# A change to a kernel

A Trainium2 kernel in raw Bass. Each change is traced through the code before it is run; then its result is given, and at the end why.

## The inputs

From the reference program:

~~~python
D_MODEL = 1024
BATCH = 1
SEQ = 1024
DEPTH = 1
N_MEM = 256
D_MIX = D_MODEL
RET_WIDTH = D_MIX // 2
RET_HEADS = 4
RET_HEAD_DIM = RET_WIDTH // RET_HEADS
POOL_WIDTH = D_MIX - RET_WIDTH
POOL_WINDOWS = (2, 4, 8, 16)
POOL_GROUP = POOL_WIDTH // len(POOL_WINDOWS)
IN_COLS = 4 * RET_WIDTH + POOL_WIDTH
CHUNK = 128
ROPE_BASE = 10000.0
XA_HEADS = 4
XA_HEAD_DIM = D_MODEL // XA_HEADS
D_FF = ((8 * D_MODEL // 3 + 255) // 256) * 256
CONV_WIDTH = 3
EPS = 1e-6
DEPTH_2 = 2
N_A_LAYERS = DEPTH_2 // 2
N_B_LAYERS = DEPTH_2 - N_A_LAYERS
HEAD_DIM = 128
GDN_HEADS = D_MODEL // HEAD_DIM
GDN_DK = HEAD_DIM
GDN_DV = HEAD_DIM
GDN_WIDTH = GDN_HEADS * HEAD_DIM
CONV_K = 4
CHUNK_2 = 64
FOX_HEADS = D_MODEL // HEAD_DIM
FOX_WIDTH = FOX_HEADS * HEAD_DIM
Q_BLOCK = 128
_drawn_inputs = setup_inputs
def setup_inputs(seed=0):
    out = dict(first_inputs(seed))
    for name, value in second_inputs(seed + 1).items():
        if name != "x":
            out[name + "_2"] = value
    return out
def setup_inputs(seed=0):
    import zlib
    import numpy as np
    out = dict(_drawn_inputs(seed))
    spreads = {}
    factors = {'ret_gn_g': 5.262,
     'xa_norm_g': 8.0,
     'mem_norm_g': 8.0,
     'ffn_norm_g': 3.037,
     'ffn_conv_b': 6.038,
     'kv_k_norm_2': 3.038,
     'fox_q_norm_2': 4.098}
    for name, (base, spread) in spreads.items():
        noise = np.random.default_rng([zlib.crc32(name.encode()), seed]).standard_normal(out[name].shape)
        drawn = base * np.exp(spread * noise) if base else spread * noise
        out[name] = __import__('jax').numpy.asarray(drawn.astype(out[name].dtype))
    for name, factor in factors.items():
        out[name] = (out[name] * factor).astype(out[name].dtype)
    return out
~~~

## The kernel

This version passes the check below. Parts that the changes do not touch are left out, as marked.

~~~python
import math
from contextlib import ExitStack
import numpy as np
import concourse.bass as bass
from concourse import mybir
F32 = mybir.dt.float32
F32R = mybir.dt.float32r
I32 = mybir.dt.int32
ALU = mybir.AluOpType
ACT = mybir.ActivationFunctionType
AX_X = mybir.AxisListType.X
P = 128
S = 1024
D = 1024
KT = D // P
HALF = 512
NB = S // P
EPS = 1e-6
N_MEM = 256
RET_HEADS, RET_DH = 4, 128
# ... lines 21 to 26 left out
GDN_HEADS, GDN_DK = 8, 128
FOX_HEADS, FOX_D = 8, 128
# ... lines 29 to 41 left out
T_GDN = T_FF + 2 * PAIRS + 2 * FF_STEPS
# ... lines 43 to 57 left out
    at = {slab: i for i, slab in enumerate(order + [(m, KT - 1) for m in FINAL])}
# ... lines 59 to 102 left out
N_AB = 2 * GDN_HEADS
N_SMALL = N_AB + FOX_HEADS
# ... lines 105 to 123 left out
def build(nc, w_stream, x_t, mem_t, positions, vecs, rows, small_w, pool_w, consts, x_spill, c_rows, out):
    ctx = ExitStack()
    with ctx:
        def sb(name, shape, dt=F32):
            return ctx.enter_context(nc.sbuf_tensor(name, shape, dt))
        def sem(name):
            return ctx.enter_context(nc.semaphore(name))
        raw = [sb(f"w_raw{i}", [P, KT, P]) for i in range(2)]
        whi = [sb(f"w_hi{i}", [P, KT, P], F32R) for i in range(2)]
        wlo = [sb(f"w_lo{i}", [P, KT, P], F32R) for i in range(2)]
        const = sb("const", [P, CONST_COLS])
        vec = sb("vec", [P, VEC_COLS])
# ... lines 136 to 143 stand in the diff
        rn = sb("rstd_cols", [P, 8 * NB])
        state = sb("state", [P, P])
        rhs_r = sb("rhs_r", [P, P])
        v_new = sb("v_new", [P, P])
        eps, unit_col = sb("eps", [P, 1]), sb("unit_col", [P, 1])
        both_g = sb("both_g", [P, KT])
        sum_w = sb("sum_w", [P, KT, 2])
        hhi = sb("h_hi", [P, KT, S], F32R)
        hlo = sb("h_lo", [P, KT, S], F32R)
        xres = sb("xres", [P, KT, S])
        H = sb("head", [P, 4, S])
        N = sb("norm", [P, 4, S])
# ... lines 156 to 167 left out
        X = xres[:, :, :].rearrange("p k s -> p (k s)")
        Nf = N[:, :, :].rearrange("p k s -> p (k s)")
        def X4(i):
            return X[:, i * S:(i + 1) * S]
        GP0, GP1 = X[:, 0:S + 3], X[:, S + 3:2 * (S + 3)]
        G0 = 2 * (S + 3)
        AT, MT, TI, TT, V_RAW = [X[:, G0 + i * S:G0 + (i + 1) * S] for i in range(5)]
        XB = X[:, G0 + 5 * S:G0 + 5 * S + HALF]
# ... lines 176 to 180 left out
        pool_flat = poolw[0:N_BLK, :, :].rearrange("p a c -> p (a c)")
        B_T, B_W = pool_flat[:, 0:SQ], pool_flat[:, SQ:2 * SQ]
# ... lines 183 to 189 stand in the diff
        def diagonal(plane):
            return plane.rearrange("(b x) -> b x", x=BLK * (P + 1))[:, 0:BLK * P].rearrange("b (r c) -> b r c", c=P)[:, :, 0:BLK]
# ... lines 192 to 196 left out
        V_FEAT, V_TOK, K_TOK, P_TOK, STATES = [X4(i) for i in range(5)]
        SWAPPED = (X4(5), X4(6))
        W_POOL = PAD + S
        POOL_U, POOL_B = [X[:, 5 * S + i * W_POOL:5 * S + (i + 1) * W_POOL] for i in range(2)]
        POOL_C, POOLED = Nf[:, 0:W_POOL], Nf[:, W_POOL:W_POOL + S]
# ... lines 202 to 204 left out
        pa, pb = ps[0][:, :], ps[1][:, :]
# ... lines 206 to 210 left out
        def chunks(ap):
            return ap.rearrange("p (n c) -> p n c", c=P)
# ... lines 213 to 216 left out
        ident, ones, triu = cn("ident"), cn("ones"), cn("triu")
# ... lines 218 to 223 left out
        small_step, small_split = sem("small_step"), sem("small_split")
# ... lines 225 to 248 left out
        gates_mm, gates_out, gates_e, gates_ready = sem("gates_mm"), sem("gates_out"), sem("gates_e"), sem("gates_ready")
        cum_mm, gc_out, gc_diff, gc_ready = sem("cum_mm"), sem("gc_out"), sem("gc_diff"), sem("gc_ready")
        gd_conv, gd_silu, gd_sq, gd_ss, gd_root = (sem("gd_conv"), sem("gd_silu"), sem("gd_sq"), sem("gd_ss"),
                                                   sem("gd_root"))
        g_out, rows_moved = sem("g_out"), sem("rows_moved")
        zeroed, planes_zero = sem("zeroed"), sem("planes_zero")
        rows_in, gd_diff, gd_exp, gd_causal = sem("rows_in"), sem("gd_diff"), sem("gd_exp"), sem("gd_causal")
        n1_in, gd_growth, gd_qg = sem("n1_in"), sem("gd_growth"), sem("gd_qg")
# ... lines 257 to 274 left out
        RET, GDN, FOX = RET_HEADS, GDN_HEADS, FOX_HEADS
        NMIX, NMEM, NXA, NFF, NFIN, NGDN, NGP, NFOX, NFP = range(9)
# ... lines 277 to 286 left out
        SQ_FIN, SQ_FOX, SQ_FP = KT * NFIN, KT * NFOX, KT * (NFP + 1)
# ... lines 288 to 303 left out
        FO_MM, FO_ADDED = PART + KT - 1, PART
        def fo_units(lo, hi):
# ... lines 306 to 312 stand in the diff
            return gp[f % 2][:, half(1 - c)] if c or f < KT - 2 else N[:, f % 2, half(c)]
        def parts_done(order, lo, hi):
# ... lines 315 to 323 left out
        GDN_TILE = (1, 0, 2, 3)
# ... lines 325 to 328 left out
        def _(sp):
            sp.dma_start(raw[0][:, :, :], w_stream[0]).then_inc(w_loaded[0], 16)
            for k in range(KT):
                if k == 1:
                    sp.dma_start(raw[1][:, :, :], w_stream[1]).then_inc(w_loaded[1], 16)
                sp.dma_start(xres[:, k, :], x_t[k]).then_inc(x_loaded[k], 16)
            def load_pair(i):
                for t in range(2):
                    sp.wait_ge(w_split, 2 * i + t - 1)
                    sp.dma_start(raw[t][:, :, :], w_stream[2 * i + t]).then_inc(w_loaded[t], 16)
            with sp.Fori(1, T_GDN // 2) as i:
                load_pair(i)
            def g_row(h):
                return rows_of(g_rows, h)
            for n in range(T_FOX - T_GDN):
                t, src = T_GDN + n, T_GDN + n
                if t < T_GO:
                    src = T_GDN + n // 4 * 4 + GDN_TILE[n % 4]
                sp.wait_ge(w_split, t - 1)
                sp.dma_start(raw[t % 2][:, :, :], w_stream[src]).then_inc(w_loaded[t % 2], 16)
                if n == 3:
                    sp.wait_ge(zeroed, 1)
                    sp.dma_start(whole(t_plane), chunks(TI)).then_inc(planes_zero, 16)
# ... lines 352 to 367 stand in the diff
                    sp.dma_start(B_MT[:, 0:SQ].rearrange("p (r c) -> p r c", c=BLK), diagonal(mt_plane)).then_inc(diag_in, 16)
                if n == 5 or (n % 4 == 2 and 0 < h < GDN):
                    sp.wait_ge(diag_inv, h + 1)
                    sp.dma_start(diagonal(t_plane), B_T.rearrange("p (r c) -> p r c", c=BLK)).then_inc(t_out, 16)
                    sp.dma_start(diagonal(tt_plane), B_TT[:, 0:SQ].rearrange("p (r c) -> p r c", c=BLK)).then_inc(tt_out, 16)
                    sp.wait_ge(gd_attn, h + 1)
                    sp.wait_ge(t_out, 16 * (h + 1))
                    sp.dma_start(chunks(TI), whole(t_plane)).then_inc(ti_in, 16)
                    if h:
                        sp.wait_ge(ch_vn_mm, NB * h)
                    sp.wait_ge(tt_out, 16 * (h + 1))
                    sp.dma_start(chunks(TT), whole(tt_plane)).then_inc(tt_in, 16)
                if n == 4 * GDN + 6:
                    sp.wait_ge(ch_s_mm, NB * GDN)
                    sp.wait_ge(spilled, 16 * KT)
                    for k in range(KT):
                        sp.dma_start(xres[:, k, :], x_spill[k]).then_inc(x_loaded[k], 16)
            with sp.Fori(T_FOX // 2, T_FO // 2) as i:
                load_pair(i)
            for n, runs in enumerate(FO_PIECES):
                t = T_FO + n
                sp.wait_ge(w_split, t - 1)
                for e, i, width in runs:
                    sp.dma_start(raw[t % 2][:, e:e + width, :],
                                 w_stream[T_FO + i // KT][:, i % KT:i % KT + width, :]).then_inc(w_loaded[t % 2], 16)
            for k in range(KT):
                sp.wait_ge(tile_added, 3 * KT + k + 1)
                sp.dma_start(out[k][:, half(0)], xres[:, k, half(0)]).then_inc(stored, 16)
        @block.gpsimd
        def _(pool):
# ... lines 398 to 401 left out
            def split_slot(t, s, turn, into=None):
# ... lines 403 to 406 left out
                nc.gpsimd.tensor_tensor(wlo[d][:, :, :], raw[s][:, :, :], whi[d][:, :, :].bitcast(F32),
                                        ALU.subtract).then_inc(w_split, 1)
# ... lines 409 to 411 left out
            pool.dma_start(H[:, 3, :].bitcast(I32), positions.broadcast_to([P, S])).then_inc(pos_loaded, 16)
            for dst, src in ((const[:, :], consts), (row[:, :], rows.broadcast_to([P, N_SMALL])),
                             (small_raw[:, :, :], small_w), (poolw[:, :, :], pool_w)):
                pool.dma_start(dst, src).then_inc(const_loaded, 16)
            pool.wait_ge(vec_loaded, 16)
            pool.wait_ge(const_loaded, 64)
            fcols = small_raw[:, :, N_AB:N_SMALL]
# ... lines 419 to 428 stand in the diff
                    split_slot(2 * i + s, s, i + 1)
            with pool.Fori(1, T_WOUT // 2) as i:
# ... lines 431 to 440 left out
            def fox_slot(i, j):
# ... lines 442 to 450 left out
                nc.gpsimd.tensor_tensor(wlo[s][:, :, :], raw[s][:, :, :], whi[s][:, :, :].bitcast(F32),
                                        ALU.subtract).then_inc(w_split, 1)
            def add_y():
                for k in range(KT):
                    pool.wait_ge(post_scaled, k + 1)
                    nc.gpsimd.tensor_tensor(xres[:, k, :], xres[:, k, :], yt[:, k, :], ALU.add).then_inc(tile_added, 1)
# ... lines 457 to 467 left out
            for k in range(OUT_POOL):
                pool.wait_ge(post_scaled, 2 * KT + k + 1)
                nc.gpsimd.tensor_tensor(xres[:, k, half(1)], xres[:, k, half(1)], yt[:, k, half(1)],
                                        ALU.add).then_inc(out_ready, 1)
        @block.tensor
        def _(pe):
            mm = nc.tensor.matmul
            def dot3(dst, w_hi, w_lo, a_hi, a_lo, first, last):
                mm(dst, w_hi, a_hi, start=first, stop=False)
                mm(dst, w_hi, a_lo, start=False, stop=False)
                return mm(dst, w_lo, a_hi, start=False, stop=last)
# ... lines 479 to 600 left out
            def norm_sum(j, width=S):
                pe.wait_ge(sq_added, KT * (j + 1))
                src = N[:, 2, :] if j != NMEM else H[:, 1, 0:N_MEM]
# ... lines 604 to 801 left out
            gemm_pair(T_FF, hhi, hlo, HFF, ff_start)
            for q in range(2, 4):
                pe.wait_ge(tile_out, EV_FF + q - 1)
                gemm_tile(T_FF + q, q % 2, hhi, hlo, S)
# ... lines 806 to 810 left out
            with pe.Fori(1, FF_STEPS // 2) as r:
                for b in range(2):
# ... lines 813 to 824 stand in the diff
                    last = nc.tensor.transpose(pb[:, n * w:(n + 1) * w], ck(src[0:w, :], n), ident[0:w, 0:w])
                last.then_inc(done, 1)
            def gdn_start(s):
                if 1 <= s <= SUM_PE:
# ... lines 829 to 833 left out
                    for n in range(NB):
                        mm(pa[:, 2 * n:2 * n + 2], ck(N[:, k, :], n), sum_w[:, k, :], start=(k == n == 0), stop=False)
                if s == 7:
                    pe.wait_ge(sq_added, SQ_FIN + 2 * KT)
                    for n in range(NB):
                        for j in range(2):
                            last = mm(pa[:, 2 * n + j:2 * n + j + 1], ck(ACC[j], n), ones[:, 0:1], start=False, stop=(n == NB - 1 and j == 1))
# ... lines 841 to 844 left out
                if s == 14:
                    narrow(0, N_AB, gates_mm)
# ... lines 847 to 860 stand in the diff
            def gdn_chunk(g, n, step):
                u, k = NB * g + n, H[:, g % 2, :]
                if step == 0 and n:
                    pe.wait_ge(ch_s, u)
                    mm(pa[:, 0:P], ck(k, n), state[:, :], start=True, stop=True).then_inc(ch_ks, 1)
                if step == 1:
                    pe.wait_ge(ch_r, u + 1)
                    mm(pa[:, HALF:HALF + P], ck(TT, n), rhs_r[:, :], start=True, stop=True).then_inc(ch_vn_mm, 1)
                    if n:
                        mm(ck(pb, n), state[:, :], ck(N[:, 1, :], n), start=True, stop=False)
                if step == 2:
                    pe.wait_ge(ch_vn, u + 1)
                    mm(ck(pb, n), v_new[:, :], ck(AT, n), start=(n == 0), stop=True)
                    mm(pa[:, P:2 * P], ck(N[:, 2, :], n), v_new[:, :], start=True, stop=True).then_inc(ch_s_mm, 1)
            def gdn_front(h, s):
                k, q = H[:, h % 2, :], yt[:, h, :]
                at = front_at(h)
                if s == key_sums_at(h):
                    pe.wait_ge(gd_sq, 2 * h + 1)
                    if h == 0:
                        pe.wait_ge(gates_out, 1)
# ... lines 882 to 987 left out
            for w in range(GDN + 1):
                among = gdn_among(w)
                if w < GDN:
                    for j in range(4):
                        t = T_GDN + 4 * w + j
                        pe.wait_ge(tile_out, EV_GDN + 4 * w + j - 1)
                        gemm_tile(t, t % 2, hhi, hlo, S, HGDN if w == j == 0 else None, among, 16 * j)
# ... lines 995 to 1002 left out
            pe.wait_ge(norm_rstd, S_GP + 1)
# ... lines 1004 to 1014 stand in the diff
                if s == 41:
                    pe.wait_ge(norm_rstd, S_FOX + 1)
                    pe.wait_ge(gates_out, F_OUT + 2)
                    spread(pb, R_H).then_inc(norm_wide, 1)
                if s == 44:
                    pe.wait_ge(wide_out, 4)
                    pe.wait_ge(gates_ready, F_READY + 1)
                    mm(pb[:, 0:64], triu, tiny[:, 11, :], start=True, stop=True)
# ... lines 1023 to 1029 stand in the diff
                else:
                    pe.wait_ge(fx_qk, g + 1)
                for c in range(0, (q + 1) * P, HALF):
                    w = min(HALF, (q + 1) * P - c)
                    last = mm(pa[:, c:c + w], ck(yt[:, g, :], q), H[:, g % 2, c:c + w], start=True, stop=True)
                last.then_inc(fx_s_mm, 1)
            def fox_turn(g, q, r):
# ... lines 1037 to 1040 left out
                for b in range(4 * r, min(q + 1, 4 * r + 4)):
                    last = nc.tensor.transpose(ck(pb, b - 4 * r), X4(3 + q % 2)[:, b * P:(b + 1) * P], ident)
# ... lines 1043 to 1090 left out
            for w in range(FOX + 1):
# ... lines 1092 to 1100 left out
                else:
                    pe.wait_ge(tile_out, EV_FO)
                    for s in range(64):
                        among(s)
                        half_groups(fo_groups(s - 1), fo_groups(s))
                        if s == 48:
                            pe.wait_ge(fx_s, NB * FOX)
# ... lines 1108 to 1114 left out
        def _(act):
            A = nc.scalar.activation
            steps = [0]
            def done(ins):
                steps[0] += 1
                ins.then_inc(act_step, 1)
            def settle():
                act.wait_ge(act_step, steps[0])
            def square(j, k, src):
# ... lines 1124 to 1126 left out
                A(squares(j, k), src, ACT.Square).then_inc(sq_ready, 1)
            def root(j, width=S):
                act.wait_ge(norm_mm, j + 1)
                dst = N[:, 3, :] if j != NMEM else H[:, 1, N_MEM:2 * N_MEM]
                A(dst, pa[:, 0:width], ACT.Sqrt, bias=eps[:, 0:1], scale=1.0 / D).then_inc(norm_root, 1)
# ... lines 1132 to 1374 left out
            act.wait_ge(fin_scaled, 2)
            A(R_TMP, R_TMP, ACT.Sqrt, bias=eps[:, 0:1], scale=1.0 / D).then_inc(norm_root, 1)
# ... lines 1377 to 1386 stand in the diff
                done(A(row[:, 0:GDN], row[:, 0:GDN], ACT.Exp))
                settle()
                A(tiny[:, 3, :], tiny[:, 3, :], ACT.Ln, bias=1.0).then_inc(gates_e, 1)
            def gdn_decays():
# ... lines 1391 to 1396 stand in the diff
                A(tiny[:, 10, :], tiny[:, 7, :], ACT.Exp).then_inc(gc_out, 1)
            def gdn_rows():
                act.wait_ge(cum_mm, 2)
                A(XB[0:64, 0:P], pb[0:64, P:2 * P], ACT.Copy).then_inc(g_out, 1)
                act.wait_ge(g_out, 1)
                act.dma_start(g_rows, XB[0:64, 0:P]).then_inc(rows_moved, 16)
            NL = len(LEVELS)
            def gdn_tile(h, j):
                n = 3 * h + j
                act.wait_ge(tile_out, EV_GDN + 4 * h + j + 1)
                if j == 3:
# ... lines 1408 to 1424 left out
                A(gdn_dst(h, j), gdn_dst(h, j), ACT.Silu).then_inc(gd_silu, 1)
            def gdn_front(h, s):
# ... lines 1427 to 1435 stand in the diff
                    A(V_RAW, gdn_dst(h, 0), ACT.Square).then_inc(gd_sq, 1)
                if s == (29 if h else 44):
                    act.wait_ge(gd_diff, h + 1)
                    A(TI, TI, ACT.Exp).then_inc(gd_exp, 1)
# ... lines 1440 to 1451 left out
                if s == at + 6:
                    act.wait_ge(n1_in, 16 * (h + 1))
# ... lines 1454 to 1457 left out
            def gdn_back(g, w, s):
# ... lines 1459 to 1494 left out
                if s == at + 7:
                    act.wait_ge(go_scaled, g + 1)
# ... lines 1497 to 1502 stand in the diff
                        hi_y(KT - 2 if s == 8 else KT - 1)
                    if w:
# ... lines 1505 to 1516 stand in the diff
                act.wait_ge(norm_mm, j + 1)
                A(cols, pa[:, 0:NB], ACT.Sqrt, bias=eps[:, 0:1], scale=1.0 / D).then_inc(norm_root, 1)
# ... lines 1519 to 1535 left out
            def hi_half(c):
                act.wait_ge(fx_y, 2 * FOX - 1 + c)
# ... lines 1538 to 1546 left out
            def fox_gates():
# ... lines 1548 to 1550 left out
                A(tiny[:, 3, :], tiny[:, 3, :], ACT.Ln, bias=1.0).then_inc(gates_e, 1)
# ... lines 1552 to 1558 left out
            for w in range(FOX + 1):
                g, h = w - 1, w
                for s in range(65):
                    if w == FOX and s < KT - 1:
                        hi_y(s)
# ... lines 1564 to 1572 stand in the diff
                        A(WIDE_FOX, pb, ACT.Copy).then_inc(wide_out, 1)
                        for j in range(2):
                            fox_square(0, j)
                        fox_gates()
                    if w == 0 and s == 46:
                        act.wait_ge(cum_mm, C_MM + 2)
                        A(N[0:64, 2, 0:P], pb[0:64, P:2 * P], ACT.Copy).then_inc(c_out, 1)
                        act.wait_ge(c_out, 1)
                        act.dma_start(c_flat, N[0:64, 2, 0:P]).then_inc(rows_moved, 16)
                    if h < FOX and s == 50:
                        if h:
# ... lines 1584 to 1590 stand in the diff
                        if j == 0:
                            if h >= 2:
# ... lines 1593 to 1596 left out
                        elif j == 2:
# ... lines 1598 to 1601 left out
                            evac(t, 0, X4(6), t % 2)
# ... lines 1603 to 1612 left out
                    for q in range(NB):
# ... lines 1614 to 1617 left out
                        for r in range(q // 4 + 1):
                            if g >= 0 and s == 6 * q + 1 + r:
# ... lines 1620 to 1623 left out
                                A(X4(5)[:, r * HALF:r * HALF + n], pb[:, 0:n], ACT.Copy).then_inc(fx_pt, 1)
# ... lines 1625 to 1644 left out
        def _(dve):
            V = nc.vector
            steps = [0]
            def done(ins):
                steps[0] += 1
                ins.then_inc(dve_step, 1)
            def settle():
                dve.wait_ge(dve_step, steps[0])
            def add_square(j, k):
# ... lines 1654 to 1656 left out
                src = squares(j, k)
                dve.wait_ge(sq_ready, n + 1)
                if k == 0:
                    if j:
                        dve.wait_ge(norm_mm, j)
                    V.tensor_copy(ssq, src).then_inc(sq_added, 1)
                else:
                    dve.wait_ge(sq_added, n)
                    V.tensor_tensor(ssq, ssq, src, ALU.add).then_inc(sq_added, 1)
# ... lines 1666 to 1670 left out
            def lo_part(p, k, src, dst_hi, dst_lo):
                dve.wait_ge(h_hi_done, KT * p + k + 1)
                V.tensor_tensor(dst_lo[:, k, :], src, dst_hi[:, k, :].bitcast(F32), ALU.subtract).then_inc(h_lo_done, 1)
            def norm_to_h(j, p, c, src, gain, dst_hi, dst_lo):
# ... lines 1675 to 1679 left out
                for k in range(KT):
                    if k >= 2:
                        dve.wait_ge(h_lo_done, KT * p + k - 1)
                    if gain is None:
                        V.tensor_tensor(t(k), src(k), r, ALU.mult).then_inc(norm_scaled, 1)
                    else:
                        V.scalar_tensor_tensor(t(k), src(k), vc(gain, k), r, ALU.mult, ALU.mult).then_inc(norm_scaled, 1)
# ... lines 1687 to 1694 left out
            for k in range(KT):
                dve.wait_ge(h_hi_done, KT * HMIX + k + 1)
                V.scalar_tensor_tensor(hlo[:, k, :], xres[:, k, :], vc("mix_g", k), hhi[:, k, :].bitcast(F32), ALU.mult,
                                       ALU.subtract).then_inc(h_lo_done, 1)
# ... lines 1699 to 1771 left out
            def pool(j, win):
# ... lines 1773 to 1781 left out
                src, dst, step = POOL_U, POOL_B, 1
                while step < win:
                    done(V.tensor_tensor(dst[:, PAD:], src[:, PAD:], src[:, PAD - step:W - step], ALU.add))
                    settle()
                    src, dst = dst, (POOL_C if dst is POOL_B else POOL_B)
# ... lines 1787 to 1884 left out
            def conv(i, j, v, cols, t_down=None):
# ... lines 1886 to 1902 left out
                V.tensor_scalar(c, a[:, 2:2 + S], at("ff_w", 2 * 2 * PAIRS + q), at("ff_b", q), ALU.mult, ALU.add).then_inc(ff_taps, 1)
# ... lines 1904 to 1906 left out
                V.scalar_tensor_tensor(c, a[:, 1:1 + S], at("ff_w", 2 * PAIRS + q), c, ALU.mult, ALU.add).then_inc(ff_taps, 1)
# ... lines 1908 to 1910 left out
                V.scalar_tensor_tensor(c, a[:, 0:S], at("ff_w", q), c, ALU.mult, ALU.add).then_inc(ff_conv, 1)
# ... lines 1912 to 1915 left out
            def act_low(i, b, j):
                dve.wait_ge(act_hi_done, 2 * i + (j + 1))
                V.tensor_tensor(act_lo[:, 2 * b + j, :], H[:, 2 * j, :], act_hi[:, 2 * b + j, :].bitcast(F32),
                                ALU.subtract).then_inc(act_lo_done, 1)
            def down_add(i, t0, m):
# ... lines 1921 to 1925 left out
                V.tensor_tensor(xres[:, m, :], ps[m % 2][:, :], xres[:, m, :], ALU.add).then_inc(down_ev, 1)
# ... lines 1927 to 1965 left out
            def lo_gained(k):
                dve.wait_ge(h_hi_done, KT * HGDN + k + 1)
                V.scalar_tensor_tensor(hlo[:, k, :], xres[:, k, :], both_g[:, k:k + 1], hhi[:, k, :].bitcast(F32), ALU.mult,
                                       ALU.subtract).then_inc(h_lo_done, 1)
# ... lines 1970 to 1991 left out
            V.memset(TI, 0.0).then_inc(zeroed, 1)
# ... lines 1993 to 2006 left out
            def t3(i):
                return tiny[:, i, :].rearrange("p (n h) -> p n h", h=8)
            def bias_row(at):
                return row[:, at:at + 8].rearrange("p (a h) -> p a h", a=1).broadcast_to([P, NB, 8])
# ... lines 2011 to 2022 stand in the diff
                settle()
                done(V.reciprocal(tiny[:, 6, :], tiny[:, 6, :]))
                settle()
                V.scalar_tensor_tensor(t3(5), t3(4), -1.0, bias_row(0), ALU.mult, ALU.mult).then_inc(gates_ready, 1)
# ... lines 2027 to 2032 stand in the diff
            NL = len(LEVELS)
# ... lines 2034 to 2114 left out
            def gdn_front(h, s):
# ... lines 2116 to 2122 left out
                if s == (27 if h else 42):
                    dve.wait_ge(rows_in, 16 * (h + 1))
# ... lines 2125 to 2138 left out
                if s == (30 if h else 45):
                    dve.wait_ge(gd_exp, h + 1)
                    V.tensor_tensor(chunks(TI), chunks(TI), over(cn("causal"), NB), ALU.mult).then_inc(gd_causal, 1)
# ... lines 2142 to 2153 left out
            def gdn_back(g, w, s):
                if s in (1, 3, 5):
                    tap(g, 2, (5 - s) // 2)
                for l, b in enumerate(LEVELS):
# ... lines 2158 to 2163 left out
                    if s == at + 2 and l < NL - 1:
# ... lines 2165 to 2167 left out
                        V.tensor_tensor(even(TI, b), even(TI, b), pa[:, HALF:S].rearrange("p (a b) -> p a b", b=b),
                                        ALU.add).then_inc(inv_t, 1)
# ... lines 2170 to 2173 left out
                if s >= at and (s - at) // 3 < NB:
                    n = (s - at) // 3
                    u, col = NB * g + n, n * GDN + g
                    if (s - at) % 3 == 0:
# ... lines 2178 to 2182 left out
                        else:
                            dve.wait_ge(ch_ks, (NB - 1) * g + n)
                            V.scalar_tensor_tensor(rhs_r[:, :], pa[:, 0:P], tiny[:, 10, col:col + 1], ck(N[:, 3, :], n), ALU.mult,
                                                   ALU.add).then_inc(ch_r, 1)
                    if (s - at) % 3 == 2:
# ... lines 2188 to 2190 left out
                        else:
                            dve.wait_ge(ch_s, u)
                            V.scalar_tensor_tensor(state[:, :], state[:, :], tiny[:, 8, col:col + 1], pa[:, P:2 * P], ALU.mult,
                                                   ALU.add).then_inc(ch_s, 1)
# ... lines 2195 to 2227 left out
            for w in range(GDN + 1):
                for s in range(65):
                    if w == GDN and 2 <= s < KT:
                        lo_part(HGO, s - 2, yt[:, s - 2, :], hhi, hlo)
                    if (w, s) in ((GDN, 9), (GDN, 54)):
                        k = KT - 2 if s == 9 else KT - 1
                        lo_part(HGO, k, yt[:, k, :], hhi, hlo)
# ... lines 2235 to 2237 left out
                        gdn_back(w - 1, w, s)
                    if w < GDN:
# ... lines 2240 to 2249 stand in the diff
                        if f < KT - 1:
                            dve.wait_ge(share_mm, (PART + KT - 1) * n + PART + f + 1)
# ... lines 2252 to 2254 left out
                        V.tensor_tensor(yt[:, m, :], yt[:, m, :], gp[m % 2][:, :], ALU.add).then_inc(share_added, 1)
# ... lines 2256 to 2274 left out
            for k in range(KT):
                for c in range(2):
# ... lines 2277 to 2280 left out
                    else:
                        dve.wait_ge(sq_added, SQ_FOX + 2 * (k - 1) + c + 1)
                        V.tensor_tensor(N[:, 2, half(c)], N[:, 2, half(c)], pb[:, half(c)], ALU.add).then_inc(sq_added, 1)
            def fox_gates():
                dve.wait_ge(norm_root, NFOX + 1)
                V.reciprocal(R_H, R_H).then_inc(norm_rstd, 1)
# ... lines 2287 to 2292 stand in the diff
                settle()
                V.scalar_tensor_tensor(tiny[:, 3, :], tiny[:, 2, :], -1.0, tiny[:, 2, :], ALU.mult, ALU.max).then_inc(gates_e, 1)
                dve.wait_ge(gates_e, F_E + 2)
                V.scalar_tensor_tensor(tiny[:, 11, :], tiny[:, 2, :], 0.0, tiny[:, 3, :], ALU.min, ALU.subtract).then_inc(gates_ready, 1)
            def fox_sums():
                dve.wait_ge(cum_mm, C_MM + 1)
                within, total = [pb[:, i * 64:(i + 1) * 64].rearrange("p (n h) -> p n h", h=FOX) for i in range(2)]
                done(V.tensor_copy(t3(12)[:, 0, :], total[:, 0, :]))
                for n in range(1, NB - 1):
                    settle()
                    done(V.tensor_tensor(t3(12)[:, n, :], t3(12)[:, n - 1, :], total[:, n, :], ALU.add))
                done(V.tensor_copy(t3(13)[:, 0, :], within[:, 0, :]))
                settle()
                V.tensor_tensor(t3(13)[:, 1:NB, :], within[:, 1:NB, :], t3(12)[:, 0:NB - 1, :], ALU.add).then_inc(c_ready, 1)
# ... lines 2307 to 2340 left out
            def half_add_square(c, f):
                n, ssq, src = SQ_FP + KT * c + f, N[:, 2, half(c)], half_squares(c, f)
                dve.wait_ge(sq_ready, n + 1)
                if f == 0:
                    dve.wait_ge(norm_mm, NFP)
                    V.tensor_copy(ssq, src).then_inc(sq_added, 1)
                else:
                    dve.wait_ge(sq_added, n)
                    V.tensor_tensor(ssq, ssq, src, ALU.add).then_inc(sq_added, 1)
            def half_adds(lo, hi):
                for m, c, f in fo_units(lo, hi):
                    if f is None:
                        continue
                    if m < FO_A:
                        dve.wait_ge(share_mm, FO_MM + FO_A + KT * c + f + 1)
                        dve.wait_ge(tile_out, EV_FO + m + 1)
                        V.tensor_tensor(yt[:, m, half(c)], yt[:, m, half(c)], gp[(FO_A + f) % 2][:, half(c)],
                                        ALU.add).then_inc(share_added, 1)
# ... lines 2359 to 2363 left out
            def half_lo(c):
                dve.wait_ge(h_hi_done, KT * HFO + KT + c)
                V.tensor_tensor(hlo[:, KT - 1, half(c)], yt[:, KT - 1, half(c)], hhi[:, KT - 1, half(c)].bitcast(F32),
                                ALU.subtract).then_inc(h_lo_done, 1)
# ... lines 2368 to 2374 left out
            def half_x(c, k):
                dve.wait_ge(post_scaled, KT * (1 + c) + k + 1)
                V.tensor_tensor(xres[:, k, half(c)], xres[:, k, half(c)], pb[:, half(k % 2)], ALU.add).then_inc(tile_added, 1)
# ... lines 2378 to 2503 left out
    got = run_bass_kernel_spmd(nc, [arrays], core_ids=[0]).results[0]["out_t"]
    return got.reshape(D, S).T.reshape(1, S, D)
~~~

## The check

Each version is built for the chip and then run in the instruction-level simulator with its race detector on. The run must end, and the outputs must be finite and agree with the reference within bounds. A version can fail by a data race, a semaphore race, a deadlock, NaN or inf, wrong values, a read of memory that it has not written, or a refusal by the build. The simulator fills memory that was never written with NaN and refuses most reads of bytes that still belong to an earlier tile. The race detector takes semaphore waits and drains, with what follows from them, as order. Queue order serves between TensorE's matmuls and transposes, except in the row-tile case below; on another engine it does not order a compute instruction's write after an earlier compute instruction's read, whatever the distance. It also counts as data races, when nothing orders them, two engines on one PSUM bank and 32-partition quadrant, reads included; two matmuls from different row tiles of one tiling mode into one bank and quadrant; and two Pool instructions in which different Q7 cores both read or both write the same 16 partitions, the cores being counted from each operand's start partition. A wait on an engine's compute instruction covers its earlier compute instructions. Most reads of SBUF or PSUM bytes last written under another tensor's name are refused, padding included.

## Change 1, to the kernel above

~~~diff
--- before.py
+++ after.py
@@ -136,8 +136,7 @@
         row = sb("row", [P, N_SMALL])
         poolw = sb("poolw", [P, 4, P])
         small_raw = sb("small_raw", [P, KT, N_SMALL])
-        small_hi = sb("small_hi", [P, KT, N_SMALL], F32R)
-        small_lo = sb("small_lo", [P, KT, N_SMALL], F32R)
+        small_hl = sb("small_hl", [P, KT, 2 * N_SMALL], F32R)
         tiny = sb("tiny", [P, 16, 64])
         stat = sb("stat", [P, 32])
         by_head = sb("gdn_cols", [P, 2, 7, NB])
@@ -183,7 +182,7 @@
         W_PLANE = (P + 1) * P
         mt_plane, t_plane, tt_plane = [nc.dram_tensor(name, (NB * W_PLANE,), F32, kind="Internal").ap()
                                        for name in ("mt_plane", "t_plane", "tt_plane")]
-        g_rows = nc.dram_tensor("g_rows", (NB * GDN_HEADS, P), F32, kind="Internal").ap()
+        g_rows = nc.dram_tensor("g_rows", (GDN_HEADS * NB, P), F32, kind="Internal").ap()
         c_flat = c_rows.rearrange("h n t -> (h n) t")
         def whole(plane):
             return plane.rearrange("(n x) -> n x", x=W_PLANE)[:, 0:P * P].rearrange("n (p c) -> p n c", c=P)
@@ -306,7 +305,9 @@
             return [(m, c, f) for _, m, k, c, f in FO_GROUPS[lo:hi]
                     if (c == 1 and k == KT - 2 if f is None else k == KT - 1)]
         def rows_of(flat, h):
-            return flat.rearrange("(n h) t -> h n t", h=GDN)[h:h + 1].broadcast_to([P, NB, P])
+            return flat.rearrange("(h n) t -> h (n t)", n=NB)[h:h + 1].broadcast_to([P, S])
+        def heads_first(i):
+            return tiny[:, i, :].rearrange("p (n h) -> p h n", n=NB)
         def half(c):
             return slice(c * HALF, (c + 1) * HALF)
         def half_squares(c, f):
@@ -352,16 +353,16 @@
                     sp.dma_start(whole(tt_plane), chunks(TI)).then_inc(planes_zero, 16)
                     sp.wait_ge(rows_moved, 16)
                     sp.wait_ge(planes_zero, 32)
-                    sp.dma_start(chunks(TI), g_row(0)).then_inc(rows_in, 16)
+                    sp.dma_start(TI, g_row(0)).then_inc(rows_in, 16)
                 if n % 4 == 3 and 0 < n // 4 < GDN:
                     h = n // 4
                     sp.wait_ge(inv_x_mm, len(LEVELS) * h)
-                    sp.dma_start(chunks(TI), g_row(h)).then_inc(rows_in, 16)
+                    sp.dma_start(TI, g_row(h)).then_inc(rows_in, 16)
                 h = (n - 5) // 4 if n > 5 else 0
                 if n == 4 or (n % 4 == 1 and 0 < h < GDN):
                     if h:
                         sp.wait_ge(ch_s_mm, NB * h)
-                    sp.dma_start(chunks(N[:, 1, :]), g_row(h)).then_inc(n1_in, 16)
+                    sp.dma_start(N[:, 1, :], g_row(h)).then_inc(n1_in, 16)
                     sp.wait_ge(gd_mt, h + 1)
                     sp.dma_start(whole(mt_plane), chunks(MT)).then_inc(mt_out, 16)
                     sp.wait_ge(mt_out, 16 * (h + 1))
@@ -419,10 +420,12 @@
             gain = vec[:, VEC_AT["kv_g"]:VEC_AT["kv_g"] + KT].rearrange("p (k a) -> p k a", a=1)
             nc.gpsimd.tensor_tensor(fcols, fcols, gain.broadcast_to([P, KT, FOX]), ALU.mult).then_inc(small_step, 1)
             pool.wait_ge(small_step, 1)
-            nc.gpsimd.tensor_copy(small_hi[:, :, :], small_raw[:, :, :]).then_inc(small_step, 1)
-            pool.wait_ge(small_step, 2)
-            nc.gpsimd.tensor_tensor(small_lo[:, :, :], small_raw[:, :, :], small_hi[:, :, :].bitcast(F32),
-                                    ALU.subtract).then_inc(small_split, 1)
+            for c, width in ((0, N_AB), (N_AB, FOX)):
+                nc.gpsimd.tensor_copy(small_hl[:, :, 2 * c:2 * c + width], small_raw[:, :, c:c + width]).then_inc(small_step, 1)
+            pool.wait_ge(small_step, 3)
+            for c, width in ((0, N_AB), (N_AB, FOX)):
+                nc.gpsimd.tensor_tensor(small_hl[:, :, 2 * c + width:2 * (c + width)], small_raw[:, :, c:c + width],
+                                        small_hl[:, :, 2 * c:2 * c + width].bitcast(F32), ALU.subtract).then_inc(small_split, 1)
             def split_pair(i):
                 for s in range(2):
                     pool.wait_ge(pe_slot, 2 * i + s - 1)
@@ -813,12 +816,17 @@
                     up_at(2 * r + b + 1)
                     down_at(2 * r + b, b, 12 * r + (6 * b + T_FF + 8))
             down_at(FF_STEPS - 1, (FF_STEPS - 1) % 2, T_GDN - 2)
-            def narrow(c0, c1, done):
-                pe.wait_ge(small_split, 1)
+            def narrow(c0, width, done):
+                pe.wait_ge(small_split, 2)
+                hl = small_hl[:, :, 2 * c0:2 * (c0 + width)]
                 for k in range(KT):
                     for c in range(0, S, HALF):
-                        last = dot3(pa[0:c1 - c0, c:c + HALF], small_hi[:, k, c0:c1], small_lo[:, k, c0:c1],
-                                    hhi[:, k, c:c + HALF], hlo[:, k, c:c + HALF], k == 0, k == KT - 1)
+                        at = slice(c, c + HALF)
+                        if k == KT - 1:
+                            mm(pa[0:width, at], hl[:, k, 0:width], hlo[:, k, at], start=False, stop=False)
+                        last = mm(pa[0:2 * width, at], hl[:, k, :], hhi[:, k, at], start=(k == 0), stop=(k == KT - 1))
+                        if k < KT - 1:
+                            mm(pa[0:width, at], hl[:, k, 0:width], hlo[:, k, at], start=False, stop=False)
                 last.then_inc(done, 1)
             def narrow_turn(w, src, done):
                 for n in range(NB):
@@ -847,14 +855,14 @@
                 if s == 18:
                     pe.wait_ge(wide_out, 3)
                     pe.wait_ge(gates_out, 1)
-                    narrow_turn(N_AB, N[:, 1, :], gates_mm)
+                    narrow_turn(2 * N_AB, N[:, 1, :], gates_mm)
                 if s == 27:
                     pe.wait_ge(gates_ready, 1)
                     mm(pb[:, 0:64], triu, tiny[:, 5, :], start=True, stop=True)
                     mm(pb[:, 64:128], ones, tiny[:, 5, :], start=True, stop=True).then_inc(cum_mm, 1)
-                if s == 31:
+                if s == 30:
                     pe.wait_ge(gc_out, 1)
-                    nc.tensor.transpose(pb[0:64, 128:256], tiny[:, 7, :], ident).then_inc(cum_mm, 1)
+                    nc.tensor.transpose(pb[0:64, 128:256], heads_first(7), ident).then_inc(cum_mm, 1)
             NL = len(LEVELS)
             def even(ap, b):
                 return ap.rearrange("p (a two b) -> p a two b", two=2, b=b)[:, :, 0, :]
@@ -1004,11 +1012,11 @@
             spread(pa, R_TMP).then_inc(norm_wide, 1)
             def fox_start(s):
                 if s == 31:
-                    narrow(N_AB, N_SMALL, gates_mm)
+                    narrow(N_AB, FOX, gates_mm)
                 if s == 33:
                     pe.wait_ge(gates_out, F_OUT + 1)
                     pe.wait_ge(sq_added, SQ_FOX + 2 * KT)
-                    narrow_turn(FOX, X4(4), gates_mm)
+                    narrow_turn(2 * FOX, X4(4), gates_mm)
                 if s == 40:
                     pe.wait_ge(sq_added, SQ_FOX + 2 * KT)
                     token_sums(pa[:, 0:NB], N[:, 2, :]).then_inc(norm_mm, 1)
@@ -1023,7 +1031,7 @@
                     mm(pb[:, 64:128], ones, tiny[:, 11, :], start=True, stop=True).then_inc(cum_mm, 1)
                 if s == 46:
                     pe.wait_ge(c_ready, 1)
-                    nc.tensor.transpose(pb[0:64, 128:256], tiny[:, 13, :], ident).then_inc(cum_mm, 1)
+                    nc.tensor.transpose(pb[0:64, 128:256], heads_first(13), ident).then_inc(cum_mm, 1)
             def fox_scores(g, q):
                 if q:
                     pe.wait_ge(fx_s, NB * g + q)
@@ -1377,10 +1385,9 @@
             act.wait_ge(norm_wide, W_GDN + 1)
             A(WIDE_GDN, pb, ACT.Copy).then_inc(wide_out, 1)
             def gdn_gates():
-                act.wait_ge(gates_mm, 1)
-                A(N[0:N_AB, 1, :], pa[0:N_AB, :], ACT.Copy).then_inc(gates_out, 1)
                 act.wait_ge(gates_mm, 2)
-                A(tiny[:, 0:2, :], pb[:, 0:NB * N_AB].rearrange("p (n c) -> p n c", c=64), ACT.Copy).then_inc(gates_out, 1)
+                A(tiny[:, 0:4, :].rearrange("p i x -> p (i x)").rearrange("p (a n c) -> p n a c", a=2, n=NB),
+                  pb[:, 0:2 * NB * N_AB].rearrange("p (n a c) -> p n a c", n=NB, a=2), ACT.Copy).then_inc(gates_out, 1)
                 act.wait_ge(gates_e, 1)
                 done(A(tiny[:, 3, :], tiny[:, 3, :], ACT.Exp, scale=-1.0))
                 done(A(tiny[:, 6, :], tiny[:, 6, :], ACT.Exp, scale=-1.0))
@@ -1391,6 +1398,7 @@
                 act.wait_ge(cum_mm, 1)
                 A(tiny[:, 7, :], pb[:, 0:64], ACT.Copy)
                 A(tiny[:, 8, :], pb[:, 64:128], ACT.Copy).then_inc(gc_out, 1)
+            def gdn_decay_exps():
                 act.wait_ge(gc_diff, 1)
                 A(tiny[:, 9, :], tiny[:, 9, :], ACT.Exp)
                 A(tiny[:, 8, :], tiny[:, 8, :], ACT.Exp)
@@ -1427,9 +1435,9 @@
                 at = front_at(h)
                 if s in (16, 34, 49, 64):
                     gdn_tile(h, s // 16 - 1)
-                if s == 25:
+                if s == (25 if h else 32):
                     gdn_silu(h, 0)
-                if s == 26:
+                if s == (26 if h else 33):
                     act.wait_ge(gd_silu, 3 * h + 1)
                     if h:
                         act.wait_ge(v_turned, h)
@@ -1497,6 +1505,9 @@
                     A(R_O, R_O, ACT.Sqrt, bias=eps[:, 0:1], scale=1.0 / GDN_DK).then_inc(y_root, 1)
             for w in range(GDN + 1):
                 for s in range(65):
+                    if w == 0 and s == 15:
+                        act.wait_ge(gates_mm, 1)
+                        A(N[0:2 * N_AB, 1, :], pa[0:2 * N_AB, :], ACT.Copy).then_inc(gates_out, 1)
                     if w == GDN and s < KT - 2:
                         hi_y(s)
                     if (w, s) in ((GDN, 8), (GDN, 54)):
@@ -1505,12 +1516,14 @@
                         gdn_back(w - 1, w, s)
                     if w < GDN:
                         gdn_front(w, s)
-                    if w == 0 and s == 27:
+                    if w == 0 and s == 19:
                         gdn_gates()
                     if w == 0 and s == 28:
                         gdn_decays()
-                    if w == 0 and s == 32:
+                    if w == 0 and s == 31:
                         gdn_rows()
+                    if w == 0 and s == 34:
+                        gdn_decay_exps()
                     part_out(GO_ORDER, go_groups(w, s - 1), go_groups(w, s), 0)
             shares_out(EV_GO, 0, NGP)
             def tokens_root(j, cols):
@@ -1564,9 +1577,10 @@
                     if w == 0 and s == 33:
                         act.wait_ge(gates_mm, F_MM + 1)
                         act.wait_ge(spilled, 2 * 16 * KT)
-                        A(X4(4)[0:FOX, :], pa[0:FOX, :], ACT.Copy).then_inc(gates_out, 1)
+                        A(X4(4)[0:2 * FOX, :], pa[0:2 * FOX, :], ACT.Copy).then_inc(gates_out, 1)
                         act.wait_ge(gates_mm, F_MM + 2)
-                        A(tiny[:, 0, :], pb[:, 0:NB * FOX], ACT.Copy).then_inc(gates_out, 1)
+                        A(tiny[:, 0:2, :].rearrange("p a (n c) -> p n a c", n=NB),
+                          pb[:, 0:2 * NB * FOX].rearrange("p (n a c) -> p n a c", n=NB, a=2), ACT.Copy).then_inc(gates_out, 1)
                     if w == 0 and s == 41:
                         tokens_root(NFOX, R_H)
                         act.wait_ge(norm_wide, W_FOX + 1)
@@ -1584,7 +1598,7 @@
                             act.wait_ge(fx_s, NB * h)
                         else:
                             act.wait_ge(rows_moved, C_MOVED + 16)
-                        act.dma_start(chunks(X4(1)), rows_of(c_flat, h)).then_inc(rows_moved, 16)
+                        act.dma_start(X4(1), rows_of(c_flat, h)).then_inc(rows_moved, 16)
                     if h < FOX and s in (16, 32, 48, 64):
                         j = s // 16 - 1
                         t = T_FOX + 4 * h + j
@@ -2011,12 +2025,15 @@
             def gdn_gates():
                 ab = tiny[:, 0:2, :].rearrange("p a c -> p (a c)").rearrange("p (n c) -> p n c", c=N_AB)
                 dve.wait_ge(gates_out, 2)
+                done(V.tensor_tensor(tiny[:, 0:2, :], tiny[:, 0:2, :], tiny[:, 2:4, :], ALU.add))
+                settle()
                 done(V.tensor_tensor(ab, ab, R_H.rearrange("p (n a) -> p n a", a=1).broadcast_to([P, NB, N_AB]), ALU.mult))
                 settle()
                 done(V.tensor_tensor(t3(2), ab[:, :, 0:GDN], bias_row(GDN), ALU.add))
                 done(V.tensor_copy(t3(6), ab[:, :, GDN:N_AB]))
                 settle()
                 V.scalar_tensor_tensor(tiny[:, 3, :], tiny[:, 2, :], -1.0, tiny[:, 2, :], ALU.mult, ALU.max).then_inc(gates_e, 1)
+            def gdn_log_decays():
                 dve.wait_ge(gates_e, 2)
                 done(V.scalar_tensor_tensor(tiny[:, 4, :], tiny[:, 2, :], 0.0, tiny[:, 3, :], ALU.max, ALU.add))
                 done(V.tensor_scalar(tiny[:, 6, :], tiny[:, 6, :], 1.0, None, ALU.add))
@@ -2027,6 +2044,7 @@
             def gdn_decays():
                 dve.wait_ge(gc_out, 1)
                 V.tensor_tensor(tiny[:, 9, :], tiny[:, 8, :], tiny[:, 7, :], ALU.subtract).then_inc(gc_diff, 1)
+            def gdn_growth():
                 dve.wait_ge(gc_out, 2)
                 V.tensor_scalar(tiny[:, 10, :], tiny[:, 10, :], -1.0, None, ALU.mult).then_inc(gc_ready, 1)
                 dve.wait_ge(gc_ready, 1)
@@ -2240,10 +2258,14 @@
                         gdn_front(w, s)
                     if w == GDN and s == 53:
                         gdn_gate(GDN - 1)
+                    if w == 0 and s == 19:
+                        gdn_gates()
                     if w == 0 and s == 24:
-                        gdn_gates()
+                        gdn_log_decays()
                     if w == 0 and s == 28:
                         gdn_decays()
+                    if w == 0 and s == 36:
+                        gdn_growth()
             def add_shares(t0, ev, n, norm):
                 for f, m in enumerate(FINAL):
                     if f >= 2:
@@ -2287,6 +2309,8 @@
                 dve.wait_ge(norm_rstd, S_FOX + 1)
                 done(V.tensor_tensor(R_H2, R_H, R_H, ALU.mult))
                 dve.wait_ge(gates_out, F_OUT + 2)
+                done(V.tensor_tensor(tiny[:, 0, :], tiny[:, 0, :], tiny[:, 1, :], ALU.add))
+                settle()
                 done(V.tensor_tensor(t3(0), t3(0), by_token(t3(0), R_H), ALU.mult))
                 settle()
                 done(V.tensor_tensor(t3(2), t3(0), bias_row(N_AB), ALU.add))
~~~

### Trace

**Step 1. Hunks in order.**
- `small_hi` and `small_lo` become `small_hl [P, KT, 48]`, F32R, with the same total bytes.
- `g_rows` keeps its shape (64, 128) and its rows become (h n). `rows_of` now returns [P, S]. `heads_first` is new.
- SP writes `TI` and `N[:, 1, :]` whole from `g_row`.
- Pool: two copies and two subtracts. `small_step` reaches 3 and `small_split` reaches 2.
- PE `narrow` and `narrow_turn` work on 2*width rows. The transpose of `tiny[:, 7]` moves from s=31 to s=30 and is reordered, as is that of `tiny[:, 13]`.
- ACT: the `pa` copy moves to s=15, gates to 19, rows to 31, and the decay exps to 34. For h=0, silu moves to 32 and the square to 33.
- Fox evacuation covers 16 rows and two tiny planes. The DMA into `X4(1)` is 2D.
- DVE: adds of hi and lo; gates at 19, log decays at 24, decays at 28, growth at 36.

**Step 2. Pool split.** N_AB=16, FOX=8. For c=0, hi goes to columns 0:16 and lo to 16:32. For c=16, hi goes to 32:40 and lo to 40:48. All 48 columns are written, with no overlap. `small_step` counts the gain multiply (1) and the copies (2, 3), and `pool.wait_ge(small_step, 3)` precedes the subtracts that read hi. PE waits `small_split` 2, and only these two subtracts are printed as raising it. Both Pool writers start at partition 0, so each core keeps its own 16 partitions and the columns are disjoint. A Pool write in F32R to SBUF is the same form as `whi`.

**Step 3. `narrow` accumulation.** For gates, `hl` is columns 0:32. At k=0, `mm(pa[0:32, at], ..., start=True)` comes first, then `pa[0:16, at]` adds hi·hlo without start. Does the 16-row write disturb rows 16:32? The bits are per quadrant and column and are already set by the 32-row write, and data outside the output is untouched. For k=1..6 both add. At k=7 the 16-row add comes first and the 32-row matmul with stop comes last. Each half is 512 fp32, one bank; the second half has its own start in its own bank. Rows 0:16 hold hi·(hhi+hlo) and rows 16:32 hold lo·hhi, the same three products as `dot3`. Fox uses columns 32:48 and `pa[0:16]`, likewise right.

**Step 4. Turn and unpack, GDN.** ACT copies `pa[0:32]` to `N[0:32, 1, :]` after `gates_mm` 1. `narrow_turn(32, ...)` writes `pb[:, 32n:32n+32]`, 256 columns, inside the first bank. It waits `wide_out` 3, so ACT's `WIDE_GDN` read of `pb` is over. The ACT input is "(n a c)" with n=8, a=2, c=16. The output has a at stride 128, n at 16 and c at 1, so hi fills `tiny` 0:2 and lo fills 2:4, with three free dimensions on each side. DVE adds 2:4 into 0:2, settles, then multiplies `ab`, whose (n c) view matches. `t3(2)` is overwritten only after a further settle, which closes the write after read on plane 2. Plane 3 is written later still.

**Step 5. Fox unpack.** `narrow_turn(16, X4(4))` fills `pb[:, 0:128]`, and the output view of `tiny[:, 0:2, :]` gives a stride 64, n stride 8, c 1. Plane 0 is hi and plane 1 is lo; DVE adds them after `gates_out` F_OUT+2, then settles. GDN's use of planes 0 and 1 ended long before. Sums into `pa` at s=40 follow PE's own wait on `gates_out` F_OUT+1.

**Step 6. Row order.** `tiny[:, 7]` column is n*8+h. `heads_first` yields columns in order h*8+n, so `pb` row h*8+n holds (h, n). ACT stores 64 rows. `rows_of` reads "(h n) t -> h (n t)", row h, 1024 contiguous values; element n*128+t is g of (h, n, t), which is the layout `chunks(TI)` had. `c_flat` is "(h n) t", written and read with the same order. Both the `TI` and `N[:, 1, :]` loads were changed, and `X4(1)` too; no printed reader keeps the old order. Is the stepped transpose operand legal? It is 128 partitions by 8 by 8, with element steps only within the partition, an ordinary SBUF pattern. The Trainium skill does not name a limit that it breaks.

**Step 7. Early write of `N[:, 1, :]` at s=15.** PE reads `N[:, k, :]` for sums at earlier s, and `gates_mm` 1 comes after them in PE order. DVE's accumulators are read by PE at s=7 after `sq_added` SQ_FIN+2*KT, so the DVE work counted there is also behind `gates_mm` 1. The old code put the same wait in front of this write. The SP load into the plane follows `rows_moved` 16, which follows `cum_mm` 2 and hence the turn.

**Step 8. Semaphore chain, w=0.** PE 14 raises `gates_mm` 1; ACT 15 raises `gates_out` 1; PE 18 `gates_mm` 2; ACT 19 `gates_out` 2; DVE 19 `gates_e` 1; ACT 19 `gates_e` 2; DVE 24 `gates_ready` 1; PE 27 `cum_mm` 1; ACT 28 `gc_out` 1; DVE 28 `gc_diff` 1; PE 30 `cum_mm` 2; ACT 31 `g_out` and the DMA; ACT 34 `gc_out` 2; DVE 36 `gc_ready`. No printed link runs backwards. ACT 19 waits on DVE 19, which itself waits only on ACT's copy issued before that wait.

**Step 9. Data order in the decays.** ACT copies `tiny` 7 and 8, and `gc_out` 1 on the later one covers both. DVE's subtract waits for it, and the in-place exps wait `gc_diff` 1, so the subtract has read plane 8. PE's transpose into `pb` columns 128:256 shares the bank ACT read, and it too waits `gc_out` 1. ACT's `pb` read at 31 waits `cum_mm` 2. These close.

**Step 10. Delayed silu and square for head 0.** ACT now reaches `gd_sq` 1 at s=33, behind `act.wait_ge(cum_mm, 2)` at 31. PE's key sums wait `gd_sq` 1 at `key_sums_at(0)`. Would PE reach that before its transpose at 30? Then the two would block each other. The definition is left out. The printed head-0 decay steps are 15 later than the others (42 against 27, 44 against 29), and the new order at 30, 31, 32, 33 leaves room for key sums from 31 on. Nothing printed places them earlier. Whether DVE or ACT uses growth columns for head 0 before s=36 is also in left-out lines; the printed head-0 decay work starts at 42.

**Step 11. DVE between 24 and 36.** If DVE waits on `gd_silu` 1 there, ACT 32 needs DVE 24's `gates_ready`, already issued, so that likely closes. `gdn_growth` needs ACT 34, which needs `gc_diff` from DVE 28, already issued.

**Step 12. Weighing.** Arithmetic, layouts, counts and bank order all hold on the printed lines. The riskiest new access is the early ACT write of `N[0:32, 1, :]`, closed by `act.wait_ge(gates_mm, 1)`. The remaining doubt is a deadlock through the unseen `key_sums_at(0)`, or a builder limit on the stepped transpose. The forecast is that the version passes.

Verdict before the run: it passes the check (chance of passing: 77 in 100).

### Result

The version was refused by the build.

~~~text
AssertionError: matmul: the stationary operand (lhsT) lowers to [[1024, 128], [1, 8], [8, 8]], which must be a [K, M] pattern with exactly one free dimension (got 3 dims including the partition dim); slice or rearrange lhsT so its free dims merge (the compiler back end: "RHS AP can only have one free dimension")
  line 1002, in _: gemm_tile(t, t % 2, hhi, hlo, S, HGDN if w == j == 0 else None, among, 16 * j)
  line 495, in gemm_tile: among(s0 + 2 * k + c // HALF)
  line 990, in at: gdn_start(s)
  line 865, in gdn_start: nc.tensor.transpose(pb[0:64, 128:256], heads_first(7), ident).then_inc(cum_mm, 1)
~~~

## Trying a fix

The message refuses `heads_first(7)` as lhsT: a row step of 1024, then `[1, 8], [8, 8]`, where only one free dimension is allowed. `tiny` has 16 * 64 = 1024 elements per partition; `"p (n h) -> p h n"` steps by 8 over n inside a step of 1 over h, and these cannot merge. The change set this off by replacing `tiny[:, 7, :]` with that view; `heads_first(13)` repeats the slip. In this try the transposes read a contiguous head-first plane, while the decays still read plane 7 in token order. A repair must permute before the transpose, in an engine copy whose operands may have two free dimensions. Plane 0 serves both: its gate values are last read into `t3(2)` and `t3(6)`, or `t3(2)` for fox. Permuting in DMA would give up the contiguous loads.

~~~diff
--- before.py
+++ after.py
@@ -307,6 +307,6 @@
         def rows_of(flat, h):
             return flat.rearrange("(h n) t -> h (n t)", n=NB)[h:h + 1].broadcast_to([P, S])
-        def heads_first(i):
-            return tiny[:, i, :].rearrange("p (n h) -> p h n", n=NB)
+        def heads_first(ap):
+            return ap.rearrange("p (n h) -> p h n", n=NB)
         def half(c):
             return slice(c * HALF, (c + 1) * HALF)
@@ -863,5 +863,5 @@
                 if s == 30:
                     pe.wait_ge(gc_out, 1)
-                    nc.tensor.transpose(pb[0:64, 128:256], heads_first(7), ident).then_inc(cum_mm, 1)
+                    nc.tensor.transpose(pb[0:64, 128:256], tiny[:, 0, :], ident).then_inc(cum_mm, 1)
             NL = len(LEVELS)
             def even(ap, b):
@@ -1032,5 +1032,5 @@
                 if s == 46:
                     pe.wait_ge(c_ready, 1)
-                    nc.tensor.transpose(pb[0:64, 128:256], heads_first(13), ident).then_inc(cum_mm, 1)
+                    nc.tensor.transpose(pb[0:64, 128:256], tiny[:, 0, :], ident).then_inc(cum_mm, 1)
             def fox_scores(g, q):
                 if q:
@@ -1398,4 +1398,5 @@
                 act.wait_ge(cum_mm, 1)
                 A(tiny[:, 7, :], pb[:, 0:64], ACT.Copy)
+                A(tiny[:, 0, :].rearrange("p (h n) -> p h n", n=NB), heads_first(pb[:, 0:64]), ACT.Copy)
                 A(tiny[:, 8, :], pb[:, 64:128], ACT.Copy).then_inc(gc_out, 1)
             def gdn_decay_exps():
@@ -2328,5 +2329,7 @@
                 done(V.tensor_copy(t3(13)[:, 0, :], within[:, 0, :]))
                 settle()
-                V.tensor_tensor(t3(13)[:, 1:NB, :], within[:, 1:NB, :], t3(12)[:, 0:NB - 1, :], ALU.add).then_inc(c_ready, 1)
+                done(V.tensor_tensor(t3(13)[:, 1:NB, :], within[:, 1:NB, :], t3(12)[:, 0:NB - 1, :], ALU.add))
+                settle()
+                V.tensor_copy(tiny[:, 0, :].rearrange("p (h n) -> p h n", n=NB), heads_first(tiny[:, 13, :])).then_inc(c_ready, 1)
             dve.wait_ge(spilled, 2 * 16 * KT)
             done(V.scalar_tensor_tensor(stat[:, 24:25], vc("qn_g", 0), FOX_D ** -0.5, vc("kn_g", 0), ALU.mult, ALU.mult))
~~~

Both transposes now read one contiguous run of 64. ACT's added copy precedes the one that raises `gc_out`, and follows the gate reads through `gates_ready` and `cum_mm`; DVE's copy follows a settle and now carries `c_ready`, so no count changes. The risks are a left-out use of plane 0, and a fault hidden behind the build refusal, such as the key sums of head 0 waiting on the delayed square. A pass remains more likely. Chance of passing: 76 in 100.

The patched version passed the check.

The pass, not run on a chip, confirms the cure and that plane 0 was free, which the try settled on printed lines alone. No run tested the fox hunk alone. It costs two copies and a settle. "A repair must permute before the transpose" is false, and so is "Permuting in DMA would give up the contiguous loads": permuting the rows in the `g_rows` and `c_flat` stores, after the transpose, also keeps the loads contiguous. "so no count changes" is false of `dve_step`, which `done` raises once more.

## Why change 1 failed

The deciding rule is the builder's: a transpose on TensorE is a matmul, and its data is the stationary operand, whose free dimensions must merge into one. Within a plane of `tiny`, merging n and h in head-first order would need an outer step of 8 * 8 = 64, but that step is 1. Before the change both transposes read a whole plane with step 1, which is one free dimension.

On a chip. The build refuses this version, so no program exists and nothing reaches a chip.

The trace in hindsight. Step 6 went wrong. It asked "Is the stepped transpose operand legal?" and answered that it was "an ordinary SBUF pattern", closing on the absence of a named limit. The operand was treated like any compute read, without asking which matmul operand a transpose makes of its data.

Other printed transpose sources and narrow weight slices, such as `X4(3 + q % 2)[:, b * P:(b + 1) * P]`, `hl[:, k, :]` and the former `tiny[:, 7, :]`, have a single free dimension. That contrast marked the new operand as a form without precedent.

Step 12 named "a builder limit on the stepped transpose" as a remaining doubt but ranked the early write of `N[0:32, 1, :]` as the riskiest access. The row arithmetic in step 6 was right, and the patched version, which keeps that row order, passed. The doubt about `key_sums_at(0)` came to nothing, since the patched version keeps the delayed square too.

To carry over. When a change gives the data of a TensorE transpose, or the stationary operand of an ordinary matmul, a new view, write out its step and count pairs and confirm that the free dimensions merge into one. If they do not, the build refuses it, however correct the resulting order would be.
